# A change to a kernel

A Trainium2 kernel in Tile. Each change is traced through the code before it is run; then its result is given, and at the end why.

## The inputs

From the reference program:

~~~python
D_MODEL = 1024
BATCH = 1
SEQ = 256
DEPTH = 1
GRID_W = 64
N_MEM = 256
EPS = 1e-6
ATT_HEADS = 8
ATT_KV_HEADS = 2
ATT_HEAD_DIM = 64
ATT_WIDTH = ATT_HEADS * ATT_HEAD_DIM
KV_WIDTH = ATT_KV_HEADS * ATT_HEAD_DIM
ROPE_THETA = 10000.0
Q_BLOCK = 128
SGU_GROUPS = 4
SGU_WIDTH = 512
SGU_GROUP_CH = SGU_WIDTH // SGU_GROUPS
SGU_CHUNK = 128
IN_COLS = ATT_WIDTH + 2 * KV_WIDTH + 2 * SGU_WIDTH + 2 * D_MODEL
X_HEADS = 4
X_HEAD_DIM = 128
X_WIDTH = X_HEADS * X_HEAD_DIM
N_GROUPS = 4
EXPERTS_PER_GROUP = 4
N_EXPERTS = N_GROUPS * EXPERTS_PER_GROUP
TOP_K = 2
D_EXPERT = 512
DEPTH_2 = 2
N_MIXERS = 2
SB_HEADS = 16
SB_HEAD_DIM = D_MODEL // SB_HEADS
RET_HEADS = 8
RET_QK_DIM = D_MODEL // RET_HEADS
RET_V_DIM = 2 * RET_QK_DIM
RET_CHUNK = 128
ROPE_BASE = 10000.0
N_EXPERTS_2 = 16
EXPERTS_PER_GROUP_2 = N_EXPERTS_2 // N_GROUPS
D_EXPERT_2 = D_MODEL // 2
N_SB = (DEPTH_2 + 1) // 2
N_RET = DEPTH_2 // 2
DEEPNORM_ALPHA = (2 * DEPTH_2) ** 0.25
LN_EPS = 1e-5
def setup_inputs(seed=0):
    out = dict(first_inputs(seed))
    for name, value in second_inputs(seed + 1).items():
        if name != "x":
            out[name + "_2"] = value
    return out
def setup_inputs(seed=0):
    import zlib
    import numpy as np
    out = dict(_drawn_inputs(seed))
    spreads = {}
    factors = {'b_rg': 2.683, 'ret_gn_g_2': 8.0, 'router_b_2': 8.0}
    for name, (base, spread) in spreads.items():
        noise = np.random.default_rng([zlib.crc32(name.encode()), seed]).standard_normal(out[name].shape)
        drawn = base * np.exp(spread * noise) if base else spread * noise
        out[name] = __import__('jax').numpy.asarray(drawn.astype(out[name].dtype))
    for name, factor in factors.items():
        out[name] = (out[name] * factor).astype(out[name].dtype)
    return out
~~~

## The kernel

This version passes the check below. Parts that the changes do not touch are left out, as marked.

~~~python
from contextlib import ExitStack
import numpy as np
import concourse.bass as bass
from concourse import mybir
F32 = mybir.dt.float32
F32R = mybir.dt.float32r
I32 = mybir.dt.int32
AF = mybir.ActivationFunctionType
ALU = mybir.AluOpType
AX = mybir.AxisListType.X
PSUM = bass.MemoryType.PSUM
P = 128
D = 1024
EPS = 1e-6
LN_EPS = 1e-5
ALPHA = float((2 * 2) ** 0.25)
BIG = 1e30
XP, NX = 5, 4
DEPTH = 2
RING = 15
C_ID, C_TRI, C_NTRI, C_IOTA = 0, 128, 256, 384
C_SELA = 644
C_INVF = 645
C_COS, C_SIN = 646, 710
C_KEY16, C_KEY4 = 774, 790
C_ONE, C_NONE = 794, 795
# ... lines 27 to 33 stand in the diff
V_WR1, V_WR2 = 124, 380
V_B1, V_B2 = 636, 637
V_GF = 638
V_LNG, V_LNB = 646, 678
NVEC = 710
R_GFINAL, R_LNG, R_LNB, R_ADAG, R_SGU, R_MISC = 0, 2, 10, 18, 26, 28
M_GQ, M_GK = 0, 64
class Stream:
    def __init__(self, k, units, look):
        self.k, self.units, self.look = k, units, look
        self.tiles, self.ready, self.done, self.end = [], {}, 0, None
        self.of = {w: [i for i, u in enumerate(units) if (u[1] == "a") == w] for w in (False, True)}
    def load(self):
        i = len(self.tiles)
        t = self.k.b8(f"w{i}")
        self.k.nc.sync.dma_start(t[:], self.units[i][0])
        self.tiles.append(t)
    def fill(self, n, end=None):
        while len(self.tiles) - self.done < n and len(self.tiles) < (end or len(self.units)):
            self.load()
    def pop(self, ada):
        i = self.of[ada].pop(0)
        while len(self.tiles) <= i:
            self.load()
        self.done += 1
        if self.look:
            self.fill(self.look, self.end)
        return i
    def raw(self, ada=False):
        i = self.pop(ada)
        t = self.tiles[i]
        self.tiles[i] = None
        return t[:].rearrange("p (a b) -> p a b", a=4)
    def _split(self, i, h):
        k = self.k
        w = self.tiles[i][:, h * 1024 : (h + 1) * 1024]
        if h:
            self.tiles[i] = None
        hl = k.b8(f"hl{i}", F32R)
        wh, wl = hl[:, 0:1024], hl[:, 1024:2048]
        k.nc.scalar.copy(wh, w)
        k.nc.vector.tensor_sub(wl, w, wh.bitcast(F32))
        self.ready[i, h] = hl
    def split_ahead(self, n, h0=0):
        for j, i in enumerate(self.of[False][: n + 1]):
            if i >= len(self.tiles) or self.units[i][1] == "m":
# ... lines 80 to 98 left out
class Kernel:
    def __init__(self, ctx, tc, ap, dbg=None, stop=None):
# ... lines 101 to 106 left out
        self.pc = mk("pc", 1)
        self.mmp = mk("mm", 4, space=PSUM)
        self.auxp = mk("aux", 4, space=PSUM)
        self.n = 0
    def nm(self, s):
        self.n += 1
        return f"{s}_{self.n}"
    def b8(self, name, dt=F32, shape=(P, 2048)):
        return self.p8.tile(list(shape), dt, tag="b8", name=self.nm(name))
    def b4(self, name, dt=F32, shape=(P, 1024)):
        return self.p4.tile(list(shape), dt, tag="b4", name=self.nm(name))
    def b2(self, name, dt=F32, shape=(P, 512)):
        return self.p2.tile(list(shape), dt, tag="b2", name=self.nm(name))
    def sm(self, name, shape, dt=F32, tag=None, bufs=None):
        w = int(np.prod(shape[1:]))
        w = 1 << (w - 1).bit_length()
        if tag is None:
            tag, bufs = f"s{w}", bufs or (12 if w <= 32 else 3)
        return self.ps_.tile(list(shape), dt, tag=tag, name=self.nm(name), bufs=bufs or 2)
    def keep(self, name, shape, dt=F32):
        return self.pc.tile(list(shape), dt, tag=name, name=name)
    def mm(self, name="mm"):
        return self.mmp.tile([P, 512], F32, tag="mm", name=self.nm(name))
    def aux(self, name="ax"):
        return self.auxp.tile([P, 512], F32, tag="ax", name=self.nm(name))
    def dump(self, name, ap):
        if self.dbg is not None and name in self.dbg:
            self.nc.gpsimd.dma_start(self.dbg[name], ap)
    def cst(self, a, n=1):
        return self.C[:, a : a + n]
# ... lines 137 to 142 left out
    def rsqrt(self, ms, n, name):
# ... lines 144 to 147 left out
        nc.scalar.activation(y[:], y[:], AF.Exp, scale=-0.5)
        nc.vector.tensor_mul(t[:], y[:], y[:])
        nc.vector.tensor_mul(t[:], t[:], ms)
        nc.vector.tensor_scalar(t[:], t[:], -0.5, 1.5, ALU.mult, ALU.add)
        nc.vector.tensor_mul(y[:], y[:], t[:])
        return y
    def stats(self, x, name, st=None):
        nc = self.nc
        if st is None:
# ... lines 157 to 166 left out
    def part_stats(self, x, st, t, n):
        self.nc.vector.bn_stats(st[:, 2 * t + n, :], x[:, t * D + n * 512 : t * D + (n + 1) * 512])
    def rms(self, x, name, st=None):
# ... lines 170 to 173 left out
        nc.vector.scalar_tensor_tensor(ms[:], ms[:], EPS, mv[:, :, 1], ALU.add, ALU.add)
        return self.rsqrt(ms[:], 2, name)
    def normed(self, x, name, st=None, out=None):
        nc = self.nc
        r = self.rms(x, name, st)
        xn = self.b8(name + "n") if out is None else out
        for t in range(2):
            nc.vector.tensor_scalar(xn[:, t * D : (t + 1) * D], x[:, t * D : (t + 1) * D], r[:, t : t + 1], None, ALU.mult)
        return xn
    def rowbc(self, out, r, c0, n):
        r, c0 = r + c0 // 512, c0 % 512
        self.nc.tensor.matmul(out, self.C[:32, C_ID + r : C_ID + r + 1].to_broadcast([32, P]), self.rows[:, c0 : c0 + n], start=True, stop=True)
    def trans(self, src, name, nk, scale=None, shift=None, parts=True, full=False):
        nc = self.nc
        H = L = Y = None
        if parts:
            H = self.b8(name + "H", F32R, (P, nk, 256)) if nk > 4 else self.b4(name + "H", F32R, (P, nk, 256))
            L = self.b8(name + "L", F32R, (P, nk, 256)) if nk > 4 else self.b4(name + "L", F32R, (P, nk, 256))
        if full:
            Y = self.b8(name + "Y", F32, (P, nk, 256))
        for k2 in range(0, nk, 2):
            ps = self.aux(name)
            for k in (k2, k2 + 1):
                for t in range(2):
                    o = (k - k2) * 256 + t * P
                    nc.tensor.transpose(ps[:, o : o + P], src(t, k), self.ident)
            for k in (k2, k2 + 1):
                pv = ps[:, (k - k2) * 256 : (k - k2 + 1) * 256]
                sc = 1.0 if scale is None else (scale if isinstance(scale, float) else scale(k))
                if full or shift is not None:
                    yt = None if full else self.b2(name + "y", F32, (P, 256))
                    y = Y[:, k, :] if full else yt[:]
                    if k % 2:
                        nc.vector.tensor_scalar(y, pv, sc, 0.0 if shift is None else shift(k), ALU.mult, ALU.add)
                    elif shift is None:
                        nc.scalar.activation(y, pv, AF.Copy, scale=sc)
                    else:
                        nc.scalar.activation(y, pv, AF.Identity, bias=shift(k), scale=sc)
                    if parts:
                        nc.scalar.copy(H[:, k, :], y)
                        nc.vector.tensor_sub(L[:, k, :], y, H[:, k, :].bitcast(F32))
                else:
                    nc.scalar.activation(H[:, k, :], pv, AF.Copy, scale=sc)
# ... lines 217 to 220 left out
        for _ in gen:
# ... lines 222 to 249 left out
        ps = [self.mm("dt") for _ in range(4)]
# ... lines 251 to 278 left out
        self.ident = self.cst(C_ID, P)
# ... lines 280 to 299 left out
        ps = self.aux(name)
# ... lines 301 to 306 left out
    def block1(self):
# ... lines 308 to 312 left out
        hH, hL, _ = self.T(lambda t, k: xn[:, t * D + k * P : t * D + (k + 1) * P], "h", 8, scale=lambda k: self.vec(V_GMIX + k))
# ... lines 314 to 348 left out
        for i, (h0, nh) in enumerate(((0, 8), (8, 2))):
            src = qk[:, :, h0 * 64 : (h0 + nh) * 64].rearrange("p t (h d) -> p t h d", d=64)
            dst = qr[:, :, h0 * 64 : (h0 + nh) * 64].rearrange("p t (h d) -> p t h d", d=64)
            for t in range(2):
                xe, xo = src[:, t, :, 0:32], src[:, t, :, 32:64]
# ... lines 354 to 428 left out
        sH, sL, _ = self.T(lambda t, k: yg[:, t * 512 + k * P : t * 512 + (k + 1) * P], "sg", 4)
# ... lines 430 to 441 left out
        gH, gL, _ = self.T(lambda t, k: mn[:, t * D + k * P : t * D + (k + 1) * P], "g", 8, scale=lambda k: self.vec(V_GMEM + k))
# ... lines 443 to 445 left out
        mH, mL, _ = self.T(lambda t, k: m[:, t * D + k * P : t * D + (k + 1) * P], "m", 8, scale=0.5)
# ... lines 447 to 467 left out
        cH, cL, _ = self.T(lambda t, k: xn[:, t * D + k * P : t * D + (k + 1) * P], "c", 8, scale=lambda k: self.vec(V_GCROSS + k))
# ... lines 469 to 559 left out
    def ada_post(self):
        nc = self.nc
        while self.ada_open:
# ... lines 563 to 583 left out
            else:
                pg = self.aux("adg")
# ... lines 586 to 589 left out
    def row_tile(self, r, add=0.0):
# ... lines 591 to 602 left out
        for _ in range(n):
# ... lines 604 to 612 left out
    def first_max(self, L, n, key, name):
# ... lines 614 to 616 left out
        oh = self.sm(name + "o", [P, 2, n])
# ... lines 618 to 623 left out
    def route(self, lg, first):
# ... lines 625 to 630 left out
        else:
            el = lg[:, :, 0:16]
            m = self.sm("lm", [P, 2])
            nc.vector.tensor_reduce(m[:], el, AX, ALU.max)
# ... lines 635 to 638 left out
            nc.vector.tensor_reduce(s[:], pr[:], AX, ALU.add)
# ... lines 640 to 647 left out
            nc.vector.tensor_reduce(gs[:].rearrange("p t g -> p (t g)"), sums[:], AX, ALU.max)
            goh, _ = self.first_max(gs[:], 4, key4, "g")
        off = self.sm("of", [P, 2, 4])
        nc.vector.tensor_scalar(off[:], goh[:], BIG, -BIG, ALU.mult, ALU.add)
        ml = self.sm("ml", [P, 2, 16])
        for t in range(2):
            e3 = el[:, t].rearrange("p (g e) -> p g e", e=4)
            m3 = ml[:, t].rearrange("p (g e) -> p g e", e=4)
            nc.vector.tensor_mul(m3, e3, goh[:, t].unsqueeze(2).to_broadcast([P, 4, 4]))
            nc.vector.tensor_add(m3, m3, off[:, t].unsqueeze(2).to_broadcast([P, 4, 4]))
        o1, m1 = self.first_max(ml[:], 16, key16, "e")
        nc.vector.scalar_tensor_tensor(ml[:], o1[:], -2 * BIG, ml[:], ALU.mult, ALU.add)
        o2, m2 = self.first_max(ml[:], 16, key16, "f")
        sel = self.sm("sl", [P, 2, 16], F32R)
        nc.vector.tensor_add(sel[:], o1[:], o2[:])
# ... lines 663 to 667 left out
        nc.vector.tensor_scalar(w1[:], w2[:], 1.0, None, ALU.add)
        nc.vector.reciprocal(w1[:], w1[:])
        if first:
# ... lines 671 to 674 left out
            nc.vector.tensor_reduce(gv[:], ge[:], AX, ALU.add)
# ... lines 676 to 678 left out
        cb = self.sm("cb", [P, 2, 16])
        tp = self.sm("ct", [P, 2, 16])
        nc.vector.tensor_mul(cb[:], o1[:], bc(w1, 16))
        nc.vector.tensor_mul(tp[:], o2[:], bc(w2, 16))
        nc.vector.tensor_add(cb[:], cb[:], tp[:])
        yield cb
    def moe(self, xs, sc_v, sh_v, first, x, units, split_done=None, hook=None, st=None, tail=0, nada=(0, 0)):
        nc, tc, S = self.nc, self.tc, self.S
        gate = None
        S.look = 0
# ... lines 689 to 691 left out
        _, _, Y = self.T(lambda t, k: xs[:, t * D + k * P : t * D + (k + 1) * P], "r", 8, scale=col(sc_v), shift=None if sh_v is None else col(sh_v), parts=False, full=True)
        self.ada_post()
        xh, xl = self.split_nat(xs, "xs")
        del xs
        v0, b0 = (V_WR1, V_B1) if first else (V_WR2, V_B2)
        ps, pl = self.aux("lp"), self.aux("lg")
        for r in range(2):
            for j in range(4):
                k = 4 * r + j
                nc.tensor.matmul(ps[32 * j : 32 * j + 32, :256], self.vec(v0 + 32 * k, 32), Y[:, k, :], start=(r == 0), stop=(r == 1), tile_position=(0, 32 * j))
        del Y
        part = self.b2("lpart", F32, (P, 256))
        nc.vector.tensor_scalar(part[:], ps[:, :256], self.vec(b0), None, ALU.add)
        for t in range(2):
            nc.tensor.matmul(pl[:, t * 32 : (t + 1) * 32], part[:, t * P : (t + 1) * P], self.cst(C_SELJ, 32), start=True, stop=True)
# ... lines 707 to 712 left out
        pp = self.aux("pos")
        tri, ones = self.tri[:, :P], self.tri[:, P:]
        for o, ms in ((0, ((tri, 0),)), (16, ((tri, 1), (ones, 0))), (32, ((ones, 0), (ones, 1)))):
            for i, (m, t) in enumerate(ms):
                nc.tensor.matmul(pp[:, o : o + 16], m, sel[:, t, :], start=(i == 0), stop=(i == len(ms) - 1))
        pm = self.sm("pm", [P, 2, 16], tag="pm")
        nc.vector.scalar_tensor_tensor(pm[:], pp[:, 0:32].rearrange("p (t e) -> p t e", t=2), 1.0, sel[:].bitcast(F32), ALU.add, ALU.mult)
        nc.vector.tensor_scalar(pm[:], pm[:], -1.0, None, ALU.add)
        def dispatch(O, xts, px):
            n = len(xts)
            m, w = 4 // n, P * n
            for k0 in range(0, 8, m):
                ps = px(k0 // m)
                for c in range(m):
                    k = k0 + c
                    q = ps[:, c * w : (c + 1) * w]
                    for t in range(2):
                        ww = slice(t * D + k * P, t * D + (k + 1) * P)
                        nc.tensor.matmul(q, xh[:, ww], O[:, t, :], start=(t == 0), stop=False)
                        nc.tensor.matmul(q, xl[:, ww], O[:, t, :], start=False, stop=(t == 1))
                for i, xt in enumerate(xts):
                    xo = xt[:, k0 : k0 + m, :]
                    ip = ps[:].rearrange("p (c s) -> p c s", c=m)[:, :, i * P : (i + 1) * P]
                    nc.vector.tensor_mul(xo, ip, sc_v[:, k0 : k0 + m].unsqueeze(2).to_broadcast([P, m, P]))
                    if sh_v is not None:
                        nc.gpsimd.tensor_add(xo, xo, sh_v[:, k0 : k0 + m].unsqueeze(2).to_broadcast([P, m, P]))
        def prod(out, lhs, ws, c, start, stop):
# ... lines 740 to 742 left out
            for e in range(2):
                nc.tensor.matmul(out[64 * e : 64 * e + 64, :], lhs[:, 64 * e : 64 * e + 64], ws[e][:, c, :], start=start, stop=stop, tile_position=(0, 64 * e))
        def times(xt, get, ps):
            for kh in range(2):
                ws = get()
                for c in range(4):
                    k = kh * 4 + c
                    prod(ps[:], xt[:, k, :], ws, c, k == 0, k == 7)
                del ws
        def hidden(hid, pu, hT, ps):
            nc.vector.tensor_mul(hid[:], hid[:], pu[:])
            for c in range(4):
                nc.tensor.transpose(ps[:, c * P : (c + 1) * P], hid[:, c * P : (c + 1) * P], self.ident)
            nc.scalar.copy(hT[:], ps[:])
        def back(O, o0, PT, ps):
            for t in range(2):
                nc.tensor.transpose(ps[:, t * P : (t + 1) * P], O[:, t, o0 : o0 + P].bitcast(F32), self.ident)
            nc.scalar.copy(PT[:], ps[:, :256])
        def down(hT, get, w, PT, B, last=False):
            for n in range(2):
                ws = get()
                py = B["py"][n]
                for c in range(4):
                    prod(py[:], hT[:, c * P : (c + 1) * P], ws, c, c == 0, c == 3)
                del ws
                yh, yl = B["yh"][n], B["yl"][n]
                if gate is None:
                    nc.scalar.activation(yh[:], py[:], AF.Copy, scale=w)
                    nc.vector.scalar_tensor_tensor(yl[:], py[:], w, yh[:].bitcast(F32), ALU.mult, ALU.subtract)
                else:
                    y = B["y"]
                    nc.vector.scalar_tensor_tensor(y[:], py[:], w, gate[:, n * 512 : (n + 1) * 512], ALU.mult, ALU.mult)
                    nc.scalar.copy(yh[:], y[:])
                    nc.vector.tensor_sub(yl[:], y[:], yh[:].bitcast(F32))
                for t in range(2):
                    pc = B["pc"]
                    nc.tensor.matmul(pc[:], PT[:, t * P : (t + 1) * P], yh[:], start=True, stop=False)
                    nc.tensor.matmul(pc[:], PT[:, t * P : (t + 1) * P], yl[:], start=False, stop=True)
                    a = x[:, t * D + n * 512 : t * D + (n + 1) * 512]
                    nc.vector.tensor_add(a, a, pc[:])
                    if last:
                        self.part_stats(x, st, t, n)
        def tiles():
            return {
                "py": [self.mm("py") for _ in range(2)], "pc": self.mm("pc"), "y": None if gate is None else self.b2("y"),
                "yh": [self.b2("yh", F32R) for _ in range(2)], "yl": [self.b2("yl", F32R) for _ in range(2)],
            }
        def pair_prep(p, cb):
            O = self.b2("O", F32R, (P, 2, 256))
            nc.vector.tensor_tensor(
                O[:].rearrange("p t (e s) -> p t e s", e=4), pm[:, :, 2 * p : 2 * p + 4].unsqueeze(3).to_broadcast([P, 2, 4, 64]),
                self.cst(C_IOTA, 64).unsqueeze(1).unsqueeze(1).to_broadcast([P, 2, 4, 64]), ALU.is_equal)
            xts = [self.b4("XT", F32, (P, 8, P)) for _ in range(2)]
            dispatch(O, xts, lambda k: self.aux("px"))
            return O, xts
        def slot_weights(p, O, cb):
            wsl, pw = self.sm("ws", [P, 2], tag="ws"), self.aux("pw")
            for i in range(2):
                for t in range(2):
                    nc.tensor.matmul(pw[:, i * 16 : (i + 1) * 16], O[:, t, i * P : (i + 1) * P].bitcast(F32), cb[:, t, :], start=(t == 0), stop=(t == 1))
            for i in range(2):
                c = i * 16 + 2 * (p + i)
                nc.vector.tensor_copy(wsl[:64, i : i + 1], pw[:64, c : c + 1])
                nc.vector.tensor_copy(wsl[64:, i : i + 1], pw[64:, c + 1 : c + 2])
            return wsl
        O, xts = pair_prep(0, None)
        cb = self.sm("cbk", [P, 2, 16], tag="cbk")
        nc.vector.tensor_copy(cb[:], next(r)[:])
# ... lines 811 to 825 stand in the diff
            nc.vector.tensor_scalar(oh[:], key[:], m[:, 0:1], None, ALU.is_equal)
            nc.vector.tensor_mul(key[:], oh[:], self.cst(C_UNIT, 16))
            nc.vector.tensor_reduce(m[:, 1:2], key[:], AX, ALU.add)
            nc.vector.tensor_copy(X["ui"][:], m[:, 1:2])
# ... lines 830 to 874 stand in the diff
        S.fill(RING, S.end)
        wsl = None
        for p in range(8):
            if p % 2 == 0:
                if p:
                    O, xts = pair_prep(p, cb)
                wsl = slot_weights(p, O, cb)
            pg, pu, hid, hT, PT = self.mm("pg"), self.mm("pu"), self.b2("hid"), self.b2("hT"), self.b2("PT", F32R, (P, 256))
            times(xts[p % 2], two, pg)
            nc.scalar.activation(hid[:], pg[:], AF.Silu)
            if p == 0 and split_done is not None:
                gate = split_done()
            if p == XP - 1:
                S.look = RING - NX
            times(xts[p % 2], two, pu)
            back(O, p % 2 * P, PT, self.aux("pP"))
            hidden(hid, pu, hT, self.aux("ph"))
            del pg, pu, hid
            if p == 7:
                del xh, xl
                if hook is not None:
                    hook()
            down(hT, two, wsl[:, p % 2 : p % 2 + 1], PT, tiles(), p == 7)
            del hT, PT
            if p == XP - 1:
                extras()
                S.look = RING
                S.fill(RING, S.end)
        S.end, S.look = None, 0
    def norm2(self, x, st, name):
# ... lines 905 to 907 left out
        nc.vector.tensor_scalar(va[:], mv[:, :, 1], LN_EPS, None, ALU.add)
        rs = self.rsqrt(va[:], 2, name)
        for t in range(2):
            o = x[:, t * D : (t + 1) * D]
            nc.vector.tensor_scalar(o, o, mv[:, t, 0:1], rs[:, t : t + 1], ALU.subtract, ALU.mult)
    def last_norm(self, x, st, g, b):
# ... lines 914 to 916 left out
        nc.vector.tensor_scalar(va[:], mv[:, :, 1], LN_EPS, None, ALU.add)
        rs = self.rsqrt(va[:], 2, "nl")
        off = self.sm("nlo", [P, 1])
        nc.vector.scalar_tensor_tensor(off[:], mv[:, 1, 0:1], -1.0, rs[:, 1:2], ALU.mult, ALU.mult)
        for t, n in ((1, 1), (0, 0), (0, 1), (1, 0)):
            c = slice(n * 512, (n + 1) * 512)
            o = x[:, t * D + n * 512 : t * D + (n + 1) * 512]
            if (t, n) == (1, 1):
                nc.scalar.activation(o, o, AF.Identity, bias=off[:], scale=rs[:, 1:2])
                nc.gpsimd.tensor_mul(o, o, g[:, c])
                nc.gpsimd.tensor_add(o, o, b[:, c])
            else:
                nc.vector.scalar_tensor_tensor(o, o, mv[:, t, 0:1], g[:, c], ALU.subtract, ALU.mult)
                nc.vector.scalar_tensor_tensor(o, o, rs[:, t : t + 1], b[:, c], ALU.mult, ALU.add)
            (nc.scalar if t else nc.sync).dma_start(self.ap["out"][t * P : (t + 1) * P, c], o)
    def affine(self, x, g, b, name):
        nc, pin = self.nc, self.tc.keep_in_program_order
        for t in range(2):
            o = x[:, t * D : (t + 1) * D]
            pin(nc.vector.scalar_tensor_tensor(o, o, ALPHA, g[:], ALU.mult, ALU.mult))
            if b is not None:
                pin(nc.vector.scalar_tensor_tensor(o, b[:], ALPHA, o, ALU.mult, ALU.add))
        self.dump(name, x[:])
    def residual(self, x, y, gate, t, n):
        nc = self.nc
        o = x[:, t * D + n * 512 : t * D + (n + 1) * 512]
        tmp = self.b2("rs")
        nc.vector.tensor_mul(tmp[:], y, gate[:, n * 512 : (n + 1) * 512])
        nc.vector.tensor_add(o, o, tmp[:])
    def stick(self, x, rows, gate):
        nc = self.nc
        tT = self.ada[0]
        hH, hL, _ = self.T(lambda t, k: x[:, t * D + k * P : t * D + (k + 1) * P], "b", 8, scale=lambda k: tT[:, 8 + k : 9 + k], shift=lambda k: tT[:, k : k + 1])
        self.ada_post()
        self.S.look = 7
        qT, kT, v = self.b8("qT", F32, (P, 8, 256)), self.b8("kT", F32, (P, 8, 256)), self.b8("v", F32, (P, 2, 1024))
        oH, oL = self.b8("oH", F32R, (P, 8, 256)), self.b8("oL", F32R, (P, 8, 256))
        def proj(i):
            def ev(dst, sc):
                def f(j, ps):
                    nc.scalar.activation(dst[:, i * 4 + j, :], ps, AF.Copy, scale=sc)
# ... lines 958 to 963 left out
        tri, ntri = self.cst(C_TRI, P), self.cst(C_NTRI, P)
        none_ = self.cst(C_NONE).to_broadcast([P, P])
        def zs(c):
            out = [self.aux("z0"), self.aux("z1")]
            for kt in range(2):
                q0 = kt * P
                for i in range(2):
                    r = slice(64 * i, 64 * i + 64)
                    o = out[i][:, 0:256] if kt == 0 else out[i][:, 256:384]
                    nc.tensor.matmul(o, kT[r, c, kt * P : (kt + 1) * P], qT[r, c, q0:256], start=(kt == 0), stop=(kt == 1), tile_position=(64 * i, 0))
            sps = []
            for z in out:
                e = self.b2("se", F32, (P, 384))
                nc.scalar.activation(e[:], z[:, :384], AF.Abs)
                nc.scalar.activation(e[:], e[:], AF.Exp, scale=-1.0)
                nc.scalar.activation(e[:], e[:], AF.Ln, bias=1.0)
                sp = self.b2("sp", F32, (P, 3, P))
                nc.vector.scalar_tensor_tensor(sp[:].rearrange("p a b -> p (a b)"), z[:, :384], 0.0, e[:], ALU.max, ALU.add)
                nc.gpsimd.tensor_mul(sp[:, 0::2, :], sp[:, 0::2, :], tri.unsqueeze(1).to_broadcast([P, 2, P]))
                sps.append(sp)
            return out, sps
        def rest(c, out, sps):
            az = []
            for z, sp in zip(out, sps):
# ... lines 988 to 991 left out
                a = self.b2("a", F32, (P, 3, P))
                nc.scalar.activation(a[:].rearrange("p a b -> p (a b)"), z[:, :384], AF.Exp)
                nc.gpsimd.affine_select(a[:, 0::2, :], a[:, 0::2, :], [[0, 2], [1, P]], ALU.is_gt, 0.0, base=0, channel_multiplier=-1)
                az.append(a)
            return az
        def pv(c, az):
            po = self.aux("so")
            for i in range(2):
                a = az[i][:].rearrange("p a b -> p (a b)")
                h = 2 * c + i
                r = slice(64 * i, 64 * i + 64)
                w0, w1 = v[:, 0, h * 64 : h * 64 + 64], v[:, 1, h * 64 : h * 64 + 64]
                nc.tensor.matmul(po[r, 0:128], w0, a[:, 0:128], start=True, stop=True, tile_position=(0, 64 * i))
                nc.tensor.matmul(po[r, 128:256], w0, a[:, 128:256], start=True, stop=False, tile_position=(0, 64 * i))
                nc.tensor.matmul(po[r, 128:256], w1, a[:, 256:384], start=False, stop=True, tile_position=(0, 64 * i))
            nc.scalar.copy(oH[:, c, :], po[:, :256])
            nc.vector.tensor_sub(oL[:, c, :], po[:, :256], oH[:, c, :].bitcast(F32))
        def attend(cs, step):
            prev = None
            for c in cs:
                zz = zs(c)
                step()
                if prev is not None:
# ... lines 1015 to 1022 left out
        attend(range(4), lambda: [next(fill, None) for _ in range(next(steps))])
# ... lines 1024 to 1028 left out
        ps = [[self.mm("dn") for _ in range(2)] for _ in range(2)]
        def ev_r(n):
            def f(t, ps):
                self.residual(x, ps[:], gate, t, n)
# ... lines 1033 to 1050 left out
        after = [self.row_tile(R_LNG), self.row_tile(R_LNB)]
        self.S.look = 11
# ... lines 1053 to 1088 left out
    def retain(self, x, rows):
        nc = self.nc
        tT = self.ada[2]
        hH, hL, _ = self.T(lambda t, k: x[:, t * D + k * P : t * D + (k + 1) * P], "e", 8, scale=lambda k: tT[:, 8 + k : 9 + k], shift=lambda k: tT[:, k : k + 1])
        self.ada_post()
        self.S.look = 5
# ... lines 1095 to 1098 left out
        o = [self.b8("o0"), self.b8("o1")]
        def ev_rot(dst, i):
            held = {}
            def f(j, ps):
                held[j] = ps
                if j % 2:
                    a, b = held.pop(j - 1), ps
                    t1, t2 = self.b2("t1", F32, (P, 256)), self.b2("t2", F32, (P, 256))
# ... lines 1107 to 1114 left out
        def proj(i):
            yield from self.denseT(hH, hL, 2, ev_rot(qT, i))
            yield from self.denseT(hH, hL, 2, ev_rot(kT, i))
            vv = self.b8("rv", F32, (P, 2, 1024))
            self.rv[i] = vv
            for n in range(2):
                def ev(t, ps, n=n):
                    nc.scalar.copy(vv[:, t, n * 512 : (n + 1) * 512], ps[:])
                yield from self.dense(hH, hL, 2, ev)
        self.rv = {}
        def sc(c, h0):
            out = [self.aux("r0"), self.aux("r1")]
            for kt in range(2):
                for ab in range(2):
                    for i in range(2):
                        r = slice(64 * i, 64 * i + 64)
                        q = out[i][:, 0:256] if kt == 0 else out[i][:, 256:384]
                        nc.tensor.matmul(q, kT[r, 2 * c + ab, kt * P : (kt + 1) * P], qT[r, 2 * c + ab, kt * P : 256], start=(ab == 0), stop=(ab == 1), tile_position=(64 * i, 0))
            pts = []
            for i in range(2):
                pt = self.b2("rp", F32, (P, 384))
# ... lines 1136 to 1139 left out
        def ov(h0, pts):
            for i in range(2):
                h = h0 + i
                vv = self.rv[h // 4]
                cs = slice((h % 4) * 256, (h % 4 + 1) * 256)
                po = self.aux("ro")
# ... lines 1146 to 1148 left out
                for t in range(2):
                    nc.scalar.copy(o[t][:, h * 256 : (h + 1) * 256], po[:, t * 256 : (t + 1) * 256])
        def attend(i, step):
            prev = None
            for c in (2 * i, 2 * i + 1):
                pts = sc(c, 2 * c)
                step()
                if prev is not None:
# ... lines 1157 to 1164 left out
        def s1():
            for _ in range(3):
# ... lines 1167 to 1169 left out
        def gates():
            for n in range(4):
                def ev(t, ps, n=n):
                    sg = self.b2("sg")
                    nc.scalar.activation(sg[:], ps[:], AF.Silu)
# ... lines 1175 to 1177 left out
        def group_norm(hs):
# ... lines 1179 to 1186 left out
            nc.vector.tensor_scalar(va[:], mv[:, :, 1], LN_EPS, None, ALU.add)
            rs = self.rsqrt(va[:], 2 * n, "grs")
            for a, h in enumerate(hs):
                for t in range(2):
                    q = o[t][:, h * 256 : (h + 1) * 256]
                    nc.vector.tensor_scalar(q, q, mv[:, 2 * a + t, 0:1], rs[:, 2 * a + t : 2 * a + t + 1], ALU.subtract, ALU.mult)
# ... lines 1193 to 1195 left out
        attend(1, lambda: [next(fill, None) for _ in range(1)])
# ... lines 1197 to 1201 left out
        gate, g2, b2 = self.gate_row(2), self.row_tile(R_LNG + 4), self.row_tile(R_LNB + 4)
        TH, TL = [], []
        for b in range(2):
            H, L, _ = self.T(lambda t, k: o[t][:, b * D + k * P : b * D + (k + 1) * P], "q", 8, scale=lambda k: self.vec(V_GN + b * 8 + k))
# ... lines 1206 to 1209 left out
        class Cat:
            def __init__(self, ts):
                self.ts = ts
            def __getitem__(self, key):
                a, k, b = key
                return self.ts[k // 8][a, k % 8, b]
        st = self.new_stats("n2")
        def ev_r(n):
            def f(t, ps):
                self.residual(x, ps[:], gate, t, n)
# ... lines 1220 to 1224 left out
        return st, [g2, b2]
    def run(self):
# ... lines 1227 to 1231 left out
        self.S = Stream(self, plan, 6)
# ... lines 1233 to 1240 left out
        self.moe(self.normed(x, "xm", sx), self.vec(V_GMOE, 8), None, True, x, ap["e1"], hook=rows1, st=st, tail=6, nada=(4, 4))
# ... lines 1242 to 1251 left out
                self.affine(x, g, b, f"x_mix{i}")
                g = b = None
                if i == 0:
                    self.tabs = self.angles()
                return self.gate_row(2 * i + 1)
            def rows2():
                held["r"] = [self.row_tile(R_LNG + 4 * i + 2), self.row_tile(R_LNB + 4 * i + 2)]
            st = self.new_stats("xe")
            self.moe(x, self.ada[2 * i + 1][:, 8:16], self.ada[2 * i + 1][:, 0:8], False, x, ap[f"e{2 + i}"], split_done=done, hook=rows2, st=st, tail=0 if i else 8, nada=(4, 0 if i else 4))
            self.lnexp()
            if i == 0:
                self.ada_step(4)
                self.norm2(x, st, "n1")
                st, (g, b) = self.retain(x, held.pop("r"))
        self.last_norm(x, st, *held.pop("r"))
def _dense_units(W):
    K, N = W.shape
    return W.reshape(K // 512, 4, P, N // 512, 512).transpose(3, 0, 2, 1, 4).reshape(-1, P, 2048)
def _expert_units(G, U, Dn):
    def gu(W):
        return W.reshape(8, 2, 2, 4, P, 512).transpose(0, 2, 1, 4, 3, 5).reshape(8, 4, P, 2048)
    d = Dn.reshape(8, 2, 4, P, 2, 512).transpose(0, 4, 1, 3, 2, 5).reshape(8, 4, P, 2048)
    return np.concatenate([gu(G), gu(U), d], axis=1).reshape(96, P, 2048)
def _col(v):
    return v.reshape(-1, P).T
def constants():
    c = np.zeros((P, NCST), np.float32)
    i = np.arange(P)
    c[:, C_ID : C_ID + P] = np.eye(P)
    c[:, C_TRI : C_TRI + P] = i[:, None] < i[None, :]
# ... lines 1282 to 1287 stand in the diff
    inv = 1.0 / (10000.0 ** (np.arange(0, P, 2, dtype=np.float32) / np.float32(P)))
    c[:, C_INVF] = np.tile(inv.astype(np.float32), 2)
    rows = 256 // 64
    rid = np.repeat(np.arange(rows), 64).astype(np.float32)
    cid = np.tile(np.arange(64), rows).astype(np.float32)
    fr = (10000.0 ** (-np.arange(16, dtype=np.float32) / 16)).astype(np.float32)
    ang = np.concatenate([rid[:, None] * fr, cid[:, None] * fr], axis=-1).astype(np.float32)
    for t in range(2):
        c[:, C_COS + 32 * t : C_COS + 32 * t + 32] = np.cos(ang[t * P : (t + 1) * P].astype(np.float64))
        c[:, C_SIN + 32 * t : C_SIN + 32 * t + 32] = np.sin(ang[t * P : (t + 1) * P].astype(np.float64))
    c[:, C_KEY16 : C_KEY16 + 16] = 16 - np.arange(16)
    c[:, C_KEY4 : C_KEY4 + 4] = 4 - np.arange(4)
    c[:, C_ONE] = 1.0
    c[:, C_NONE] = -1.0
    lg = np.log(1.0 - np.exp2(-5.0 - np.arange(8)))
    d = np.arange(256)[None, :] - i[:, None]
    dec = np.where(d[:, None, :] >= 0, np.exp(np.maximum(d, 0)[:, None, :] * lg[None, :, None]), 0.0) * P ** -0.5
    return c, np.ascontiguousarray(dec.astype(np.float32).reshape(P, 2048))
def layout(a):
    f = lambda n: np.asarray(a[n])
    cst, decay = constants()
    perm = np.concatenate([np.arange(0, 64, 2), np.arange(1, 64, 2)])
    W = f("w_in")[0]
    heads = [0, 4, 1, 5, 2, 6, 3, 7]
    qc = np.concatenate([h * 64 + perm for h in heads])
    kc = 512 + np.concatenate([h * 64 + perm for h in range(2)])
    vc = np.arange(640, 768)
    kv = W[:, np.concatenate([kc, vc])].reshape(8, P, 256).transpose(1, 0, 2).reshape(1, P, 2048)
    ckv = f("w_ckv")[0]
    ao = f("w_att_out")[0].reshape(8, 64, D)[heads].reshape(512, D)
    d1 = np.concatenate([
        kv, _dense_units(W[:, qc]), _dense_units(W[:, 768:]),
# ... lines 1320 to 1325 left out
    s2 = np.concatenate([_dense_units(sb[:, o + 512 * i : o + 512 * i + 512]) for i in range(2) for o in (0, D, 2 * D)] + [_dense_units(f("sb_w_out_2")[0])[[0, 2, 1, 3]]])
    rw = f("ret_w_in_2")[0]
    rp = np.concatenate([np.concatenate([h * P + 64 * ab + np.arange(64) for h in (2 * c, 2 * c + 1)]) for c in range(4) for ab in range(2)])
    rq, rk, rv, rg = rw[:, :D][:, rp], rw[:, D : 2 * D][:, rp], rw[:, 2 * D : 4 * D], rw[:, 4 * D :]
    s3 = np.concatenate([_dense_units(m) for i in range(2) for m in (rq[:, 512 * i : 512 * i + 512], rk[:, 512 * i : 512 * i + 512], rv[:, D * i : D * i + D])] + [_dense_units(rg), _dense_units(f("ret_w_out_2")[0])])
    ins = {
        "x": f("x")[0], "mem": f("mem")[0], "cst": cst, "decay": decay,
# ... lines 1333 to 1343 left out
    ab = f("ada_b_2").reshape(4, 3 * D)
    for i in range(4):
        vec[:, V_ADAB + 16 * i : V_ADAB + 16 * i + 16] = _col(ab[i, : 2 * D])
# ... lines 1347 to 1352 left out
    for o, n in ((V_LNG, "ln_g_2"), (V_LNB, "ln_b_2")):
        vec[:, o : o + 32] = _col(f(n).reshape(4 * D))
# ... lines 1355 to 1360 left out
    rows[R_ADAG : R_ADAG + 8] = ab[:, 2 * D :].reshape(8, 512)
# ... lines 1362 to 1366 left out
def order():
    plan, pos = [], {}
    def take(name, n, kind="d"):
        p = pos.get(name, 0)
# ... lines 1371 to 1402 left out
def kernel(**inputs):
# ... lines 1404 to 1409 left out
    ap["out"] = nc.dram_tensor("out", (256, D), F32, kind="ExternalOutput").ap()
# ... lines 1411 to 1414 left out
    return r.results[0]["out"].reshape(1, 256, D)
~~~

## The check

Each version is built for the chip and then run in the instruction-level simulator with its race detector on. The run must end, and the outputs must be finite and agree with the reference within bounds. A version can fail by a data race, a semaphore race, a deadlock, NaN or inf, wrong values, a read of memory that it has not written, or a refusal by the build. The simulator fills memory that was never written with NaN and refuses most reads of bytes that still belong to an earlier tile. Tile gives a tile its slot at its first write; tiles of one tag take their slots in the order in which the code first writes them, while other ready work may be reordered; a deadlock over slots is found when the kernel is built.

## Change 1, to the kernel above

~~~diff
--- before.py
+++ after.py
@@ -27,7 +27,8 @@
 C_SELW = 796
 C_SELJ = 859
 C_UNIT = 891
-NCST = 907
+C_GRP = 907
+NCST = 911
 V_GMIX, V_GCROSS, V_GMEM, V_GMOE = 0, 8, 16, 24
 V_C, V_GN, V_BS = 32, 40, 56
 V_ADAB = 60
@@ -811,15 +812,16 @@
         self.tables("silu_and_others")
         self.ada_post()
         need, base = self.sm("need", [P, 16], tag="need"), self.sm("base", [P, 16], tag="base")
-        t0, tot, ci = self.sm("nd", [P, 16]), self.sm("nt", [P, 1]), self.sm("ci", [P, 1], I32, tag="ci")
+        tot, ci = self.sm("nt", [P, 1]), self.sm("ci", [P, 1], I32, tag="ci")
         nc.vector.tensor_scalar(need[:], pp[:, 32:48], 64.5, None, ALU.is_gt)
-        nc.vector.tensor_scalar(t0[:], pp[:, 32:48], 192.5, None, ALU.is_gt)
-        nc.vector.tensor_add(need[:], need[:], t0[:])
+        for i in range(1, 6):
+            nc.vector.scalar_tensor_tensor(need[:], pp[:, 32:48], 64.5 + 32 * i, need[:], ALU.is_gt, ALU.add)
         nc.vector.tensor_reduce(tot[:], need[:], AX, ALU.add)
         nc.vector.tensor_copy(ci[:], tot[:])
         nc.vector.tensor_scalar(base[:], need[:], 0.0, 64.0, ALU.mult, ALU.add)
-        def extra(X):
-            key, oh, m = X["k"], X["oh"], X["m"]
+        X = dict(k=self.sm("xk", [P, 16], tag="xk"), oh=self.sm("xo", [P, 16], tag="xo"), m=self.sm("xm", [P, 8], tag="xm"), ui=self.sm("xu", [P, 1], I32, tag="xu"), q=self.sm("xq", [P, 2, 16], tag="xq"))
+        def select():
+            key, oh, m, q = X["k"], X["oh"], X["m"], X["q"]
             nc.vector.tensor_scalar(key[:], need[:], 0.5, None, ALU.is_gt)
             nc.vector.tensor_mul(key[:], key[:], self.cst(C_KEY16, 16))
             nc.vector.tensor_reduce(m[:, 0:1], key[:], AX, ALU.max)
@@ -830,45 +832,93 @@
             nc.vector.tensor_mul(key[:], oh[:], base[:])
             nc.vector.tensor_reduce(m[:, 2:3], key[:], AX, ALU.add)
             o2 = oh[:].unsqueeze(1).to_broadcast([P, 2, 16])
-            nc.vector.tensor_mul(X["q"][:], pm[:], o2)
-            nc.vector.tensor_reduce(m[:, 4:6], X["q"][:], AX, ALU.add)
+            nc.vector.tensor_mul(q[:], pm[:], o2)
+            nc.vector.tensor_reduce(m[:, 4:6], q[:], AX, ALU.add)
             nc.vector.tensor_scalar(m[:, 4:6], m[:, 4:6], m[:, 2:3], None, ALU.subtract)
-            nc.vector.tensor_mul(X["q"][:], cb[:], o2)
-            nc.vector.tensor_reduce(m[:, 6:8], X["q"][:], AX, ALU.add)
+            nc.vector.tensor_mul(q[:], cb[:], o2)
+            nc.vector.tensor_reduce(m[:, 6:8], q[:], AX, ALU.add)
             nc.vector.tensor_sub(need[:], need[:], oh[:])
-            nc.vector.scalar_tensor_tensor(base[:], oh[:], 128.0, base[:], ALU.mult, ALU.add)
+            nc.vector.scalar_tensor_tensor(base[:], oh[:], 32.0, base[:], ALU.mult, ALU.add)
+        def extra():
+            m, W, xt, O = X["m"], X["W"], X["xt"], X["O"]
             u = nc.values_load(X["ui"][0:1, 0:1], engines=[mybir.EngineType.SP], min_val=0, max_val=85)
-            W = X["W"]
             loads = iter(range(6))
             def get():
                 i = next(loads)
                 w = W[i % len(W)]
                 nc.sync.dma_start(w[:], units[2 * i :][bass.ds(u, 1)].rearrange("a p c -> p (a c)"))
-                return (w[:].rearrange("p (a b) -> p a b", a=4),)
-            O, xt = X["O"], X["xt"]
-            nc.vector.tensor_tensor(O[:], m[:, 4:6].unsqueeze(2).to_broadcast([P, 2, P]), self.cst(C_IOTA, P).unsqueeze(1).to_broadcast([P, 2, P]), ALU.is_equal)
-            dispatch(O, [xt], lambda k: X["px"][k])
-            pw = X["px"][0]
+                return w[:].rearrange("p (a b) -> p a b", a=4)
             for t in range(2):
-                nc.tensor.matmul(pw[:, 0:1], O[:, t, :].bitcast(F32), m[:, 6 + t : 7 + t], start=(t == 0), stop=(t == 1))
+                nc.vector.tensor_tensor(O[:, t], m[:, 4 + t : 5 + t].unsqueeze(2).to_broadcast([P, 4, 32]), self.cst(C_IOTA, 32).unsqueeze(1).to_broadcast([P, 4, 32]), ALU.is_equal)
+            of = [O[:, t].rearrange("p g s -> p (g s)") for t in range(2)]
+            px, pw, pg, pu, py = X["px"], X["pw"], X["pg"], X["pu"], X["py"]
+            for k in range(8):
+                q = px[:, k * 32 : (k + 1) * 32]
+                for t in range(2):
+                    ww = slice(t * D + k * P, t * D + (k + 1) * P)
+                    nc.tensor.matmul(q, xh[:, ww], O[:, t, 0, :], start=(t == 0), stop=False)
+                    nc.tensor.matmul(q, xl[:, ww], O[:, t, 0, :], start=False, stop=(t == 1))
+            nc.vector.tensor_mul(xt[:], px[:, :256].rearrange("p (c s) -> p c s", c=8), sc_v.unsqueeze(2).to_broadcast([P, 8, 32]))
+            if sh_v is not None:
+                nc.vector.tensor_add(xt[:], xt[:], sh_v.unsqueeze(2).to_broadcast([P, 8, 32]))
+            for t in range(2):
+                nc.tensor.matmul(pw[:, 0:1], of[t].bitcast(F32), m[:, 6 + t : 7 + t], start=(t == 0), stop=(t == 1))
             nc.vector.tensor_copy(m[:, 3:4], pw[:, 0:1])
-            times(xt, get, X["pg"])
-            nc.scalar.activation(X["hid"][:], X["pg"][:], AF.Silu)
-            times(xt, get, X["pg"])
-            hidden(X["hid"], X["pg"], X["hT"], X["px"][1])
-            back(O, 0, X["PT"], X["px"][0])
-            down(X["hT"], get, m[:, 3:4], X["PT"], X)
+            for ps in (pg, pu):
+                for kh in range(2):
+                    w = get()
+                    for c in range(4):
+                        k = kh * 4 + c
+                        for j in range(4):
+                            nc.tensor.matmul(ps[32 * j : 32 * j + 32, :P], xt[:, k, :], w[:, c, j * P : (j + 1) * P], start=(k == 0), stop=(k == 7), tile_position=(0, 32 * j))
+            hid, hT, y, yh, yl = X["h"][:, 0, :], X["h"][:, 1, :], X["y"], X["yh"], X["yl"]
+            PT = [X["PT"][i // 2][:, i % 2, :] for i in range(4)]
+            nc.scalar.activation(hid, pg[:, :P], AF.Silu)
+            for t in range(2):
+                nc.tensor.transpose(pw[:, 128 * t : 128 * t + 128], of[t].bitcast(F32), self.ident)
+            for i in range(4):
+                if i % 2:
+                    nc.scalar.activation(PT[i], pw[:, :256], AF.Copy, scale=self.cst(C_GRP + i))
+                else:
+                    nc.vector.tensor_scalar(PT[i], pw[:, :256], self.cst(C_GRP + i), None, ALU.mult)
+            nc.vector.tensor_mul(hid, hid, pu[:, :P])
+            nc.tensor.transpose(px[:, :P], hid, self.ident)
+            nc.scalar.copy(hT, px[:, :P])
+            ds = [get(), get()]
+            for c in range(4):
+                for i in range(4):
+                    nc.tensor.matmul(py[32 * i : 32 * i + 32, :256], hT[:, 32 * c : 32 * c + 32], ds[i // 2][:, c, i % 2 * 256 : i % 2 * 256 + 256], start=(c == 0), stop=(c == 3), tile_position=(0, 32 * i))
+            if gate is None:
+                nc.vector.tensor_scalar(y[:], py[:, :256], m[:, 3:4], None, ALU.mult)
+            else:
+                for i in range(4):
+                    r = slice(32 * i, 32 * i + 32)
+                    nc.vector.scalar_tensor_tensor(y[r], py[r, :256], m[r, 3:4], gate[r, i * 256 : i * 256 + 256], ALU.mult, ALU.mult)
+            nc.scalar.copy(yh[:], y[:])
+            nc.vector.tensor_sub(yl[:], y[:], yh[:].bitcast(F32))
+            for t in range(2):
+                for n in range(2):
+                    pc = (pg, pu, px, pw)[2 * t + n]
+                    for i in (2 * n, 2 * n + 1):
+                        o, a = pc[:, i % 2 * 256 : i % 2 * 256 + 256], PT[i][:, t * P : (t + 1) * P]
+                        nc.tensor.matmul(o, a, yh[:], start=True, stop=False)
+                        nc.tensor.matmul(o, a, yl[:], start=False, stop=True)
+                    a = x[:, t * D + n * 512 : t * D + (n + 1) * 512]
+                    nc.vector.tensor_add(a, a, pc[:])
         def extras():
-            X = dict(
-                tiles(), k=self.sm("xk", [P, 16]), oh=self.sm("xo", [P, 16]), m=self.sm("xm", [P, 8]), ui=self.sm("xu", [P, 1], I32),
-                q=self.sm("xq", [P, 2, 16]), O=self.b2("Ox", F32R, (P, 2, P)), xt=self.b4("XTx", F32, (P, 8, P)),
-                px=[self.aux("px") for _ in range(2)], pg=self.mm("pg"), hid=self.b2("hid"), hT=self.b2("hT"),
-                PT=self.b2("PT", F32R, (P, 256)), W=[self.b8("wx") for _ in range(NX)])
-            more = nc.values_load(ci[0:1, 0:1], min_val=0, max_val=7)
+            X.update(
+                O=self.b2("Ox", F32R, (P, 2, 4, 32)), xt=self.b2("XTx", F32, (P, 8, 32)), px=self.aux("px"), pw=self.aux("pw"), pg=self.mm("pg"), pu=self.mm("pu"),
+                py=self.mm("py"), h=self.b2("h", F32, (P, 2, P)), PT=[self.b2("PT", F32R, (P, 2, 256)) for _ in range(2)], y=self.b2("y", F32, (P, 256)),
+                yh=self.b2("yh", F32R, (P, 256)), yl=self.b2("yl", F32R, (P, 256)), W=[self.b8("wx") for _ in range(NX)])
+            more = nc.values_load(ci[0:1, 0:1], min_val=0, max_val=12)
             with ExitStack() as inner:
-                for n in range(7):
+                for n in range(12):
                     inner.enter_context(tc.If(more > n))
-                    extra(X)
+                    extra()
+                    if n < 11:
+                        select()
+            X.clear()
+        select()
         two = lambda: (S.raw(), S.raw())
         S.end = S.of[False][95] + 1 + tail
         S.look = RING
@@ -1282,6 +1332,7 @@
     c[:, C_NTRI : C_NTRI + P] = -(i[:, None] >= i[None, :]).astype(np.float32)
     c[:, C_IOTA : C_IOTA + 128] = np.arange(128)
     c[:, C_SELJ : C_SELJ + 32] = i[:, None] % 32 == np.arange(32)
+    c[:, C_GRP : C_GRP + 4] = i[:, None] // 32 == np.arange(4)
     c[:, C_UNIT : C_UNIT + 16] = np.arange(16) // 2 * 12 + np.arange(16) % 2
     c[0::32, C_SELA] = 1.0
     c[0::32, C_SELW + 31] = 1.0
~~~

### Trace

1. The diff, hunk by hunk.
- Constants: `C_GRP = 907`, `NCST = 911`; `constants()` fills four columns with `i // 32 == g`.
- `need`: now the count of thresholds 64.5 + 32·i, i = 0..5, exceeded by `pp[:, 32:48]`; `t0` is removed.
- `X` small tiles move outside `extras()`, with own tags `xk`, `xo`, `xm`, `xu`, `xq`; the selection becomes `select()`, and `base` steps by 32.
- `extra()` is rewritten for 32 slots: `O` [P,2,4,32] F32R, `xt` [P,8,32], PSUM `px`, `pw` (tag ax), `pg`, `pu`, `py` (tag mm), four `PT` views, `y`, `yh`, `yl`.
- `extras()`: 12 nested `If` blocks, `max_val=12`, `select()` after each `extra()` but the last, one `select()` before the main loop.

2. Is 12 enough? Each of 256 tokens picks 2 experts, 512 assignments, at most 256 per expert. need = ceil((c−64)/32), up to 6 at c = 256, which the thresholds 64.5..224.5 cover. Two experts at 256 give 12. Three experts give at most (320 + 93)/32 < 13. With k experts the bound is (512 − 33k)/32, at most 12.9 for k ≥ 3. The bound holds.

3. Do the reads of `pp[:, 32:48]` stay legal? `scalar_tensor_tensor(need, pp, imm, need, is_gt, add)` has one PSUM input and one SBUF input. The Trainium skill, PSUM — Partial Sum Buffer, allows one PSUM tensor input per VectorE instruction. `pp` was written by the (ones,0),(ones,1) group.

4. Who writes what `select()` reads? `need` and `base` are written just above, `pm` earlier, `cb` by `tensor_copy(cb[:], next(r)[:])`. The first `select()` comes after all of them. With `need` all zero, `m[:,0]` = 0 and `oh` is all ones, so `ui` is a sum of units; it is loaded only inside `extra()`, which runs only if `more > n`. Trip n uses select number n+1, and n+1 ≤ more, so `need` is nonzero there. The trailing select after trip more−1 is garbage and unread. `m[:,3:4]` is written in `extra()` before its read.

5. Does tag `xm` collide? `self.normed(x, "xm", sx)` passes it only as a name to `rms` and `b8`; `sm` derives tag `s{w}` there. The X tiles have 2 slots per tag and one tile per `moe` call, freed after their last access. No slot cycle appears.

6. Dispatch. `O[:, t, g, s]` = (pm − base == s), the same for all four g. Unrouted tokens have pm = −1, giving −65 or less, no match. For k = 0, 3, 7, `q` is `px[:, 0:32]`, `[96:128]`, `[224:256]`. Each group of four matmuls ends before the next `start=True`, which clears bits and keeps data. The moving operand is 32 F32R columns with 128 output partitions, an even count, the same operand kinds as `dispatch`. `xt[d, k, s]` is then scaled by `sc_v` [P,8] broadcast to [P,8,32]; shapes agree.

7. Slot weight. `pw[(g,s), 0]` = Σ_t `of[t]`ᵀ·`m[:, 6+t]`, the weight of slot s replicated over the four quadrants, copied to `m[:,3:4]` before the transposes overwrite `pw[:, 0:256]`; Tile orders that write after the read.

8. Do the interleaved gate/up groups clobber each other? `ps[32j:32j+32, :128]` with `start=(k == 0)` for j = 0..3 opens four groups in one bank. By the same skill page, a start clears bits only on the quadrants written, and groups in different quadrants are independent. All four are column tiles at row 0, not different row tiles. k = 0 starts, k = 4 switches to the second unit, k = 7 stops. Result: `pg[(j,s), f]` for feature j·128+f. Units: per pair 12, order G kh0 e0,e1, kh1 e0,e1, U.., D n0 e0,e1, n1; `units[2*i:]` at u gives i = 0,1 gate, 2,3 up, 4,5 down. The largest index is 85 + 10 = 95.

9. Weight slot reuse. `W[i % len(W)]` with NX = 4: loads 4 and 5 reuse W[0], W[1], after the gate matmuls read them; both down units are distinct tiles, so `ds = [get(), get()]` holds both at once. On the next trip loads 0 and 1 overwrite them after the down matmuls, by Tile's tile dependencies.

10. Hidden. `hid[(j,s), f]` = silu(pg)·pu. The transpose gives `hT[f, (j,s)]`, so `hT[:, 32c:32c+32]` is feature chunk c, matching `ds[..][:, c, :]`, whose layout is (c, p) over 512 features. `py[(i,s), :256]` takes unit i//2, half i%2, that is output columns i·256..i·256+255. The gate slice `gate[r, i*256:...]` matches, and `gate` is row-broadcast over partitions. In `y[r]` the PSUM input, pointer `m[r,3:4]` and `gate[r]` all start at partition 32i. `gate` is set at p = 0 and `extras()` runs at p = 4.

11. Scatter back. `pw[(g,s), 128t+tok]` = O. `PT[i]` masks by `C_GRP+i`, leaving only quadrant i nonzero. ScalarE and VectorE alternately read the `pw` bank; Tile serialises same-bank pairs of two engines within a tensor. For t = 0, n = 0: `pc = pg`, i = 0 writes columns 0:256, i = 1 columns 256:512, each group closed before the next start. For t = 1, n = 1: `pc = pw`, i = 2, 3, added into `x[:, D+512 : D+1024]`, columns 512..1023. Correct. All 128 partitions of `y` are written from the four quadrants of `py`, so the zero mask meets no NaN. Empty slots get weight 0 and finite values. All 512 columns of each `pc` are written before `tensor_add` reads them, including the untouched halves of `pu` and `px`.

12. Is F32R handled legally? `PT[i]` is an F32R output of ScalarE Copy and VectorE `tensor_scalar`, values 0 or 1, exact. `yh` comes from `scalar.copy`, `yl` from `tensor_sub`; `O` from `is_equal`. Bitcast reads of `O` go to fp32 matmuls and transposes. `activation(..., AF.Copy, scale=AP)` from PSUM is the form used in `trans`. The column-tiled matmuls use fp32 operands only.

13. Slots. PSUM: 3 mm tiles (before: py×2, pc, pg = 4) and 2 ax tiles, within 4 each. b2: O, xt, h, PT×2, y, yh, yl = 8, each at most 2048 B per partition; before it was up to 9 (y, yh×2, yl×2, O, hid, hT, PT). b4 use drops by one. SBUF grows by 16 B of constants and five small tags, a few hundred bytes; the pool sizes are in lines left out, so no total can be formed.

14. Nesting grows from 7 to 12 `If` levels, each with a `values_load` register on SP; the Trainium skill does not say where that limit lies. Reads inside the blocks of tiles first written outside them (`m`, `ui`) are ordinary dependencies; the SP load of `ui` precedes the next select's write to it under the same tracking.

15. Weighing. No certain fault was found. The riskiest new access is the four interleaved groups in one bank, closed by `ps[32 * j : 32 * j + 32, :P]` with `tile_position=(0, 32 * j)`, one quadrant per group. Residual risks are a build refusal over space or nesting depth and the register load of `ui` against the next `select()`. The forecast is a pass.

Verdict before the run: it passes the check (chance of passing: 66 in 100).

### Result

The version passed the check.

## Why change 1 passed

A near version failed with a data race:

~~~text
PsumBankConflict: PSUM bank conflict (core 0): PE WRITE(pg_1129_8033) and the earlier PE WRITE(pg_1129_8033) both use PSUM bank 0, partitions 0-31, and nothing orders them: the earlier instruction is PE instruction #3219 and engine PE is only synchronized with PE instructions through #3214. PSUM collision: two Tensor Engine matmuls from different row tiles (stationary operands at SBUF partitions 0 and 32, tiling mode 32x128) write the same PSUM bank quadrant (partitions 0-127 and 0-127) without ordering. The PE array runs different row tiles of one tiling mode concurrently; on trn2 this is NRT error 1004 (PSUM_COLLISION) at 4 or more fp32 columns per matmul and silently wrong sums at 1-2 col [cut]
~~~

From that version to this one (the hunks that bear on the fault; 2 others are left out):

~~~diff
--- before.py
+++ after.py
@@ -871,12 +872,17 @@
                         for j in range(4):
                             nc.tensor.matmul(ps[32 * j : 32 * j + 32, :P], xt[:, k, :], w[:, c, j * P : (j + 1) * P], start=(k == 0), stop=(k == 7), tile_position=(0, 32 * j))
-            hid, hT, PT, y, yh, yl = X["hid"], X["hT"], X["PT"], X["y"], X["yh"], X["yl"]
-            nc.scalar.activation(hid[:], pg[:, :P], AF.Silu)
+            hid, hT, y, yh, yl = X["h"][:, 0, :], X["h"][:, 1, :], X["y"], X["yh"], X["yl"]
+            PT = [X["PT"][i // 2][:, i % 2, :] for i in range(4)]
+            nc.scalar.activation(hid, pg[:, :P], AF.Silu)
             for t in range(2):
                 nc.tensor.transpose(pw[:, 128 * t : 128 * t + 128], of[t].bitcast(F32), self.ident)
-            nc.scalar.copy(PT[:], pw[:, :256])
-            nc.vector.tensor_mul(hid[:], hid[:], pu[:, :P])
-            nc.tensor.transpose(px[:, :P], hid[:], self.ident)
-            nc.scalar.copy(hT[:], px[:, :P])
+            for i in range(4):
+                if i % 2:
+                    nc.scalar.activation(PT[i], pw[:, :256], AF.Copy, scale=self.cst(C_GRP + i))
+                else:
+                    nc.vector.tensor_scalar(PT[i], pw[:, :256], self.cst(C_GRP + i), None, ALU.mult)
+            nc.vector.tensor_mul(hid, hid, pu[:, :P])
+            nc.tensor.transpose(px[:, :P], hid, self.ident)
+            nc.scalar.copy(hT, px[:, :P])
             ds = [get(), get()]
             for c in range(4):
@@ -895,8 +901,7 @@
                     pc = (pg, pu, px, pw)[2 * t + n]
                     for i in (2 * n, 2 * n + 1):
-                        r = slice(32 * i, 32 * i + 32)
-                        o = pc[:, i % 2 * 256 : i % 2 * 256 + 256]
-                        nc.tensor.matmul(o, PT[r, t * P : (t + 1) * P], yh[r], start=True, stop=False, tile_position=(32 * i, 0))
-                        nc.tensor.matmul(o, PT[r, t * P : (t + 1) * P], yl[r], start=False, stop=True, tile_position=(32 * i, 0))
+                        o, a = pc[:, i % 2 * 256 : i % 2 * 256 + 256], PT[i][:, t * P : (t + 1) * P]
+                        nc.tensor.matmul(o, a, yh[:], start=True, stop=False)
+                        nc.tensor.matmul(o, a, yl[:], start=False, stop=True)
                     a = x[:, t * D + n * 512 : t * D + (n + 1) * 512]
                     nc.vector.tensor_add(a, a, pc[:])
@@ -1328,4 +1333,5 @@
     c[:, C_IOTA : C_IOTA + 128] = np.arange(128)
     c[:, C_SELJ : C_SELJ + 32] = i[:, None] % 32 == np.arange(32)
+    c[:, C_GRP : C_GRP + 4] = i[:, None] // 32 == np.arange(4)
     c[:, C_UNIT : C_UNIT + 16] = np.arange(16) // 2 * 12 + np.arange(16) % 2
     c[0::32, C_SELA] = 1.0
~~~

The scatter back at the end of `extra()` could most easily have broken. Each `pc` is one PSUM bank, written on all 128 partitions by two groups, i = 2n and 2n + 1, in columns 0:256 and 256:512.

The near version contracted over 32 partitions, with `PT[r, ...]`, `yh[r]` and `tile_position=(32 * i, 0)`. For t = 0, n = 0, `pc` is `pg` and i = 0, 1 are row tiles at partitions 0 and 32. The message names `pg_1129_8033` and stationary operands at partitions 0 and 32. It quotes no lines, but of the printed matmuls only these write a tile named `pg` from row tiles at partitions 0 and 32.

The rule is in the message and in the Trainium skill, PSUM — Partial Sum Buffer: different row tiles of one tiling mode cannot write one bank quadrant unsynchronised, even at disjoint columns. The two agree, so the near version would harm a chip run (not run).

This version keeps it right with `nc.tensor.matmul(o, a, yh[:], start=True, stop=False)`, where `a` slices `PT[i]`: a full 128-row contraction and no row tile. Each `PT[i]` is scaled by `self.cst(C_GRP + i)`, so only quadrant i contributes. The zeros are harmless because `y` is written on all 128 partitions from `py`. The remaining `tile_position=(0, 32 * j)` writes are column tiles on disjoint quadrants, which that page allows.

The trace in hindsight. The forecast was right. Step 11 covered the deciding lines, masks and closed groups, but never said that the full-row contraction avoids row tiles; step 8 applied that rule only to gate and up, and step 15 ranked those riskiest.

Step 2 is false in "need = ceil((c−64)/32), up to 6 at c = 256" only if thresholds are miscounted; recounted, 256 exceeds all six, so it holds. Step 13's "five small tags, a few hundred bytes" follows from the printed shapes and the two slots per tag in `sm`; only the pool total rested on lines left out, as that step says. Step 12 leaned on the form "used in `trans`". The result settles step 13's space doubt and step 14's nesting and `ui` doubts for the build and the simulator.

To carry over. Where a change adds matmuls with `tile_position` or 32-partition operand slices, sort them into row tiles and column tiles, and check that no two different row tiles of one tiling mode write the same PSUM bank quadrant unsynchronised. A full-row matmul with a masked stationary operand avoids this, provided the moving operand is written and finite on all partitions.
